# A change to a kernel

A Trainium2 kernel in raw Bass. Each change is traced through the code before it is run; then its result is given, and at the end why.

## The inputs

From the reference program:

~~~python
D_MODEL = 1024
BATCH = 1
SEQ = 512
DEPTH = 1
CHUNK = 64
EPS = 1e-6
A_HEADS = 8
A_HEAD_DIM = 64
A_WIDTH = A_HEADS * A_HEAD_DIM
A_LEFT_CHUNKS = 8
A_MAX_REL = 128
B_HEADS = 8
B_KEY_DIM = 64
B_VAL_DIM = 64
B_KWIDTH = B_HEADS * B_KEY_DIM
B_VWIDTH = B_HEADS * B_VAL_DIM
C_HEADS = 8
C_Q_RANK = 256
C_KV_RANK = 128
C_NOPE = 64
C_ROPE = 32
C_V = 64
C_WIDTH = C_HEADS * C_V
C_QBLOCK = 128
ROPE_BASE = 10000.0
N_BRANCH = 3
BRANCH_WIDTH = 512
D_FF = 4 * D_MODEL
IN_SPLIT_SIZES = (A_WIDTH, A_WIDTH, A_WIDTH,
                  B_KWIDTH, B_KWIDTH, B_VWIDTH, B_VWIDTH,
                  C_Q_RANK, C_KV_RANK, C_ROPE,
                  N_BRANCH * D_MODEL)
IN_COLS = sum(IN_SPLIT_SIZES)
DEPTH_2 = 2
Q_BLOCK = 128
N_MIXERS = 2
SB_HEADS = 16
SB_HEAD_DIM = D_MODEL // SB_HEADS
DIFF_HEADS = 8
DIFF_HEAD_DIM = D_MODEL // (2 * DIFF_HEADS)
DIFF_V_DIM = 2 * DIFF_HEAD_DIM
ROPE_THETA = 500000.0
ROT_DIM = DIFF_HEAD_DIM // 4
D_FF_2 = -(-8 * D_MODEL // (3 * 256)) * 256
def setup_inputs(seed=0):
    out = dict(first_inputs(seed))
    for name, value in second_inputs(seed + 1).items():
        if name != "x":
            out[name + "_2"] = value
    return out
def setup_inputs(seed=0):
    import zlib
    import numpy as np
    out = dict(_drawn_inputs(seed))
    spreads = {}
    factors = {'rel_bias': 3.809,
     'mla_q_norm_g': 8.0,
     'mla_kv_norm_g': 7.627,
     'attn_norm_2': 3.023,
     'q_norm_2': 8.0,
     'k_norm_2': 8.0,
     'lambda_q1_2': 4.648,
     'lambda_k1_2': 3.596,
     'lambda_q2_2': 3.644,
     'lambda_k2_2': 8.0,
     'sub_norm_2': 28.834,
     'ffn_norm_2': 3.21}
    for name, (base, spread) in spreads.items():
        noise = np.random.default_rng([zlib.crc32(name.encode()), seed]).standard_normal(out[name].shape)
        drawn = base * np.exp(spread * noise) if base else spread * noise
        out[name] = __import__('jax').numpy.asarray(drawn.astype(out[name].dtype))
    for name, factor in factors.items():
        out[name] = (out[name] * factor).astype(out[name].dtype)
    return out
~~~

## The kernel

This version passes the check below. Parts that the changes do not touch are left out, as marked.

~~~python
from contextlib import ExitStack
import numpy as np
import concourse.bass as bass
from concourse import mybir
ALU = mybir.AluOpType
ACT = mybir.ActivationFunctionType
F32 = mybir.dt.float32
F32R = mybir.dt.float32r
U32 = mybir.dt.uint32
I32 = mybir.dt.int32
AX = mybir.AxisListType.X
P = 128
T = 512
# ... lines 14 to 85 left out
def interleave(main, side, ratio, ahead=True):
    owed, m, s = 0.0, True, True
    while m or s:
        rest = []
        if m:
            t = next(main, None)
            m = t is not None
            if m:
                products, rest = t
                yield products, []
                if not ahead:
                    yield [], rest
                    rest = []
        owed += ratio
        while s and (owed >= 1 or not m):
            owed -= 1
            t = next(side, None)
            s = t is not None
            if s:
                yield t, rest
                rest = []
        yield [], rest
class Unit:
    def __init__(self, kind, w, k0, nk, c0, ncol, src, ev, **arg):
        self.kind, self.w, self.k0, self.nk, self.c0, self.ncol = kind, w, k0, nk, c0, ncol
        self.src, self.ev, self.arg = src, ev, arg
        self.n = ncol // P if kind == "rows" else 4
        self.chunks, self.banks = [], []
        self.done, self.act, self.dve, self.scaled = ([0] * self.n for _ in range(4))
        self.sig = self.tile = 0
# ... lines 116 to 122 left out
def rows(w, k0, nk, c0, ncol, src, ev, **arg):
    return Unit("rows", w, k0, nk, c0, ncol, src, ev, **arg)
# ... lines 125 to 147 stand in the diff
        self.g, self.P2, self.P1 = g, ((0, 1, 2), (0, 1, 2, 3))[g], ((3, 4), (4, 5))[g]
        self.PT = (("F8",) * 4, ("F8", "F0") * 2)[g]
    def X(self, i):
# ... lines 151 to 153 left out
    def i(self, i):
        return 16 * self.g + i + 1
# ... lines 156 to 167 left out
class Plan:
    def __init__(self):
        self.steps, self.chunks, self.later, self.brought, self.lows = [], [], [], set(), []
        self.banks, self.turn, self.ups = (0, 1, 2, 3), 0, []
        self.make()
        self.count()
    def add(self, *step):
        self.steps.append(step)
# ... lines 176 to 187 left out
    def low(self):
        out, self.lows = self.lows, []
        return out
# ... lines 191 to 220 left out
        if u.ev in ("bq", "bg"):
            self.defer(1, "ev2", u)
        return steps
    def heads(self, u):
# ... lines 225 to 231 left out
    def dense(self, units, more=None):
        n = 0
        for u in units:
            self.place(u)
            if u.kind == "rows":
                pieces = [(0, j * u.nk + k, j * u.nk + k + 2) for j in range(u.n) for k in range(0, u.nk, 2)]
            else:
                pieces = [(i, a, a + 2) for i in range(4) for a in range(0, 8, 2)]
            for piece in pieces:
                tick = self.low() + self.due() + (more or {}).get(n, [])
                n += 1
                if u.kind == "rows" and piece[2] % u.nk == 0:
                    tick += self.ready(u, piece[2] // u.nk - 1)
                if u.kind == "cols" and piece[2] == 8:
                    tick += self.split(u.chunks[piece[0]] + 2)
                    if piece[0] == 3:
                        tick.append(("ev", u))
                        if u.ev == "dq":
                            self.heads(u)
                yield [("mm", u, *piece)], tick
        rest = self.due(True)
        if rest:
            yield [], rest
    def run(self, ticks):
        for t in ticks:
# ... lines 257 to 263 stand in the diff
            yield [("df", d, n)]
            if n >= 8 and n % 4 == 0:
# ... lines 266 to 271 left out
    def hgrn(self):
        for _ in range(7):
# ... lines 274 to 279 left out
        ends = []
# ... lines 281 to 308 left out
        for _ in range(4):
# ... lines 310 to 314 left out
        second, a = steps(1), ATTN["C0"]
# ... lines 316 to 328 left out
    def out(self, w, k0, nk, src, norm=None, **arg):
        ncol = 1024 // nk
        return [rows(w, k0, nk, c0, ncol, src, "out", m=c0 // P, norm=norm, **arg) for c0 in range(0, D, ncol)]
# ... lines 332 to 338 stand in the diff
        uB += [rows(win, 0, 8, 3072 + j * P, P, h0, "bg", j=j, wk=4 + j) for j in range(4)]
        uF = [cols(win, 2560, 512, h0, "vcopy", to="F0"), cols(win, 2048, 512, h0, "bf")]
        uGA = self.gate_up(0, "yA")
        uC = [cols(win, 3584, 416, h0, "c")]
# ... lines 343 to 352 left out
        for idx, ff, e, norm in ((0, ff2a, 4, 4), (1, ff2b, 6, None)):
            for c in range(6):
                up, k0, nj, f = [], max(4 * c - 2, 0), 4 if c else 2, 8 + 6 * idx + c
                self.f_tile.append(tile)
                for j in range(nj):
                    c0, wk = (k0 + j) * P, (k0 + j) % 8
                    gate = rows(("w_gate_2", idx), 0, 8, c0, P, ("h", e), "fgate", wk=wk)
# ... lines 360 to 376 left out
        self.uA, self.uB, self.uF, self.uGA, self.uC, self.uGB, self.uGC, self.uO = uA, uB, uF, uGA, uC, uGB, uGC, uO
# ... lines 378 to 402 left out
                more[5] = [("column", v)]
            return more
# ... lines 405 to 416 stand in the diff
        self.run(self.dense(uF[1:]))
        self.banks = (0, 1)
        recurrence = list(self.hgrn())
        self.run(interleave(self.dense(uGA, {i: [("bf", uF[1], i)] for i in range(4)}), iter(recurrence[:-4]), 49 / 48, False))
# ... lines 421 to 461 left out
    def count(self):
        mm = act = dve = sig = xp = scaled = 0
        self.chunk_done = [0] * len(self.chunks)
        self.x_added = {}
        for step in self.steps:
            if step[0] == "mm":
                _, u, i, a, b = step
# ... lines 469 to 471 left out
                if u.kind == "cols" and i < 3 and b == 8:
                    mm += 1
                    self.chunk_done[u.chunks[i]] = mm
                if u.kind == "cols" and i == 3 and a >= 4:
                    mm += 2
                    u.done[a - 4], u.done[a - 3] = mm - 1, mm
                    self.chunk_done[u.chunks[3]] = mm
# ... lines 479 to 490 stand in the diff
                    elif u.ev in ("vcopy", "c", "dq"):
                        act, dve = act + j % 2, dve + 1 - j % 2
                    elif u.ev == "fgate":
# ... lines 494 to 503 left out
            elif step[0] == "bf":
                _, u, i = step
# ... lines 506 to 512 left out
        self.x_at = {}
        for e, units in (("out", self.uO), ("fin", self.ff1[7][1]), ("S", self.uoS[1]), ("F", self.ff2a[5][1]),
                         ("D", self.uoD[1]), ("E", self.ff2b[5][1])):
            for u in units:
                for j in range(u.n):
                    self.x_at[e, u.arg["m"] + j] = u.dve[j]
# ... lines 519 to 532 stand in the diff
    yb_h yb_l
    c_n c_u c_t c_tc c_rp c_qs c_qa c_qp c_kt c_kta c_ktd c_ks c_ka c_kd c_kp
    sb_z sb_m sb_e sb_l sb_p sb_sp sb_u sb_w sb_ws sb_o sb_yh sb_yl
    dn_tb dn_q dn_s dn_r dn_o dn_p dt_t dt_a""".split()
class Once:
    def __init__(self, e, S):
        self.e, self.S, self.seen = e, S, {}
    def wait_ge(self, name, n):
        if n > self.seen.get(name, 0):
            self.seen[name] = n
            self.e.wait_ge(self.S[name], n)
class Memory:
    def __init__(self, nc, ctx):
        def sb(n, w, dt=F32):
            return ctx.enter_context(nc.sbuf_tensor(n, [P, w], dt))
        self.x = sb("x", 8 * T)
        self.hh, self.hl = sb("hh", 8 * T, F32R), sb("hl", 8 * T, F32R)
        self.raw = [sb(f"raw{i}", 1024) for i in range(2)]
        self.wh, self.wl = [], []
        for i in range(2):
            self.wh.append(sb(f"wh{i}", 1024, F32R))
            self.wl.append(sb(f"wl{i}", 1024, F32R))
        self.R = [sb(f"R{i}", 2048, F32R) for i in range(4)]
        self.F = {f"F{i}": sb(f"F{i}", 2048) for i in range(9)}
        self.W = [sb(f"W{i}", T) for i in range(9)]
        self.st = sb("st", 22 * 8)
        self.misc, self.pos = sb("misc", 204), sb("posn", 8, I32)
        self.C, self.G = sb("C", NCONST), sb("G", NG)
        self.ps = ctx.enter_context(nc.psum_tensor("ps", [P, 8 * T], F32))
        self.bank = [self.ps[:, i * T:(i + 1) * T] for i in range(8)]
    def const(self, n, w=P):
        return self.C[:, CX[n]:CX[n] + w]
    def gain(self, n, i=0, w=1):
        return self.G[:, GX[n] + i:GX[n] + i + w]
    def f4(self, n):
        return self.F[n][:].rearrange("p (a t) -> p a t", a=4)
    def V(self, i):
        return self.F["F7"][:, i * T:(i + 1) * T]
    def stat(self, i):
        return self.st[:, 8 * (i % 16):8 * (i % 16) + 8]
# ... lines 573 to 605 left out
        s, nk = u.chunks[i] % 2, (u.nk if u.kind == "rows" else 2)
        return [b[s][:, 0:nk * u.ncol].rearrange("p (k c) -> p k c", k=nk) for b in (self.wh, self.wl)]
    def tile(self, src, k):
        ks = slice(k * T, (k + 1) * T)
        if src[0] == "merged":
            ks, i = slice((k % 4) * T, (k % 4 + 1) * T), 2 if k < 4 else 0
            return [self.R[i][:, ks], self.R[i + 1][:, ks]]
        return [b[:, ks] for b in self.pair(src)]
    def pair(self, src):
        name, c = src
        if name == "h":
            return self.hh, self.hl
        n = c % 2 if name == "f" else {"yA": 0, "yB": 1, "yC": 0, "yS0": 0, "yS1": 1, "yD0": 0, "yD1": 1}[name]
        return self.R[2 * n], self.R[2 * n + 1]
# ... lines 620 to 646 left out
    def c_value(self):
        return self.F["F6"][:].rearrange("p (t h d) -> p t h d", t=4, h=8)
# ... lines 649 to 679 left out
def tensor_program(pe, S, B, plan):
    at = Once(pe, S)
    emptied = {}
    ident = B.const("ident")
    def empty(bank):
        for name, n in emptied.get(bank, ()):
            at.wait_ge(name, n)
        return B.bank[bank]
    def transposes(bank, ins, rows=P):
        for i, a in enumerate(ins):
            last = pe.transpose(bank[0:rows, i * P:(i + 1) * P], a, ident)
        return last
# ... lines 692 to 732 left out
    def mm(u, i, a, b):
# ... lines 734 to 737 left out
    def stat(v):
        bank, ones = empty(7), B.const("onesD")
        at.wait_ge("con", 16)
        if v == 0:
            for m in range(0, 8, 2):
                at.wait_ge("n_add", m // 2 + 1)
                last = pe.matmul(bank[:], ones, B.W[m][:], start=m == 0, stop=m == 6)
        else:
            at.wait_ge("n_addp", 6 * v)
            pe.matmul(bank[:], ones, B.W[0][:], start=True, stop=False)
            at.wait_ge("n_sq", 8 * v + 8)
            last = pe.matmul(bank[:], ones, B.W[7][:], start=False, stop=True)
        last.then_inc(S["n_st"], 1)
        emptied[7] = (("n_r", 2 * v + 1),)
        if v == 2:
            bank = empty(6)
            at.wait_ge("fin_add", 6)
            pe.matmul(bank[:], ones, B.fin(0), start=True, stop=False)
            at.wait_ge("fin_sq", 8)
            pe.matmul(bank[:], ones, B.fin(7), start=False, stop=True).then_inc(S["fin_st"], 1)
            emptied[6] = (("fin_t", 1),)
    def column(v):
        bank = empty(6)
        at.wait_ge(*root_ready(H_OF_NORM[v]))
        for tt in range(4):
            last = pe.matmul(bank[:, tt:tt + 1], B.W[8][:, tt * P:(tt + 1) * P], ident[:, 0:1], start=True, stop=True)
# ... lines 764 to 818 stand in the diff
        two = [empty(b), empty(b + 1)]
        uq, uk = plan.ud[d.g][0:2]
        at.wait_ge("dt_a", 4 * uk.arg["at"] + h + 1)
        q, k = B.f4(uq.arg["to"])[:, h, qt * P:(qt + 1) * P], B.f4(uk.arg["to"])[:, h, 0:nk]
        for j in range(2):
            rr = slice(64 * j, 64 * j + 64)
# ... lines 825 to 829 left out
        bank = empty(6)
# ... lines 831 to 833 left out
        emptied[6] = (("df_p", d.i(i)),)
    def diff_product(d, h):
        pt, uv = B.f4(d.PT[h]), plan.ud[d.g][2]
        bank = empty(7)
        at.wait_ge("df_p", d.i(4 * h + 3))
        for kt in range(4):
# ... lines 840 to 843 left out
        emptied[7] = (("df_y", d.h(h)),)
# ... lines 845 to 854 left out
        bank = empty(6)
        at.wait_ge("df_sq", d.h(h))
        pe.matmul(bank[:], B.const("ones128"), B.W[7 + h % 2][:], start=True, stop=True).then_inc(S["df_st"], 1)
        emptied[6] = (("df_ln", 2 * d.h(h) - 1),)
    def h_turn(p):
        bank = empty(6)
# ... lines 861 to 863 left out
        emptied[6] = (("hg_tc", p + 1),)
    def h_decay(tt):
        b = 4 + tt % 2
        bank = empty(b)
# ... lines 868 to 870 left out
        emptied[b] = (("hg_de", tt + 1),)
    def h_exp(p, lv):
        bank = empty(6)
        A = B.const(f"A{lv}" if lv < 7 else "AQ")
# ... lines 875 to 877 left out
        emptied[6] = (("hg_xe", h_made(p, lv)),)
# ... lines 879 to 911 left out
        bank = empty(7)
# ... lines 913 to 930 left out
        emptied[7] = (("hg_d", 2 * p + 1),)
    def h_ms(p):
        bank = empty(6)
        at.wait_ge("hg_sq", p + 1)
        pe.matmul(bank[:], B.const("bd64"), B.V(3), start=True, stop=True).then_inc(S["hg_ms"], 1)
        emptied[6] = (("hg_r", 2 * p + 1),)
    def c_turn(j):
        bank = empty((6, 1)[j % 2])
# ... lines 939 to 945 left out
        bank = empty(b)
# ... lines 947 to 953 left out
        emptied[b] = (("c_qa", 4 * g + tt + 1),)
    def c_heads(g, h, n, name):
        b = (6, 1)[h % 2]
        bank = empty(b)
        src = B.F[name]
        transposes(bank, [src[:, tt * 384 + h * 96:tt * 384 + h * 96 + 96] for tt in range(4)], 96).then_inc(S["c_kt"], 1)
        emptied[b] = (("c_kta" if h % 2 else "c_ktd", 4 * g + 2 * n + h // 2 + 1),)
# ... lines 961 to 966 left out
        bank = empty(b)
# ... lines 968 to 970 left out
        emptied[b] = (("c_ka", 4 * g + tt + 1), ("c_kd", 4 * g + tt + 1))
# ... lines 972 to 1020 left out
        bank = empty(6)
        at.wait_ge("dn_o", 4 * n + 4)
        src = B.F[u.arg["raw"]]
        transposes(bank, [src[:, tt * T + h * P:tt * T + (h + 1) * P] for tt in range(4)]).then_inc(S["dt_t"], 1)
        emptied[6] = (("dt_a", 4 * n + h + 1),)
    todo = {"mm": mm, "stat": stat, "column": column, "at": attn, "df": diff, "df_norm": diff_norm,
            "h_turn": h_turn, "h_decay": h_decay, "h_exp": h_exp, "h_state": h_state, "h_score": h_score,
            "h_out": h_out, "h_ms": h_ms, "c_turn": c_turn, "c_q": c_q, "c_qt": c_qt, "c_kv": c_kv, "c_kt": c_kt,
            "sb": sb, "dt": dt}
# ... lines 1030 to 1032 left out
def scalar_program(act, S, B, plan, load_table):
    at = Once(act, S)
# ... lines 1035 to 1038 left out
        _, _, _, r, rc, _ = B.angles()
# ... lines 1040 to 1047 left out
        (_, _, _, nk, _, ncol), s = plan.chunks[n], n % 2
# ... lines 1049 to 1067 left out
    def root(v):
        to = B.fin_root(0) if v == 2 else B.W[8][:]
# ... lines 1070 to 1073 left out
        act.activation(to, to, ACT.Exp, scale=-0.5).then_inc(S["n_r"], 1)
    def root2():
        t = B.fin_root(1)
        at.wait_ge("fin_t", 2)
        act.activation(t, t, ACT.Ln, bias=eps, scale=1.0).then_inc(S["fin_a"], 1)
        at.wait_ge("fin_a", 1)
        act.activation(t, t, ACT.Exp, scale=-0.5).then_inc(S["fin_a"], 1)
    def merge(m):
        if m >= 4:
            at.wait_ge("mm", plan.uGC[-1].end())
        at.wait_ge("x_add", 8 + m + 1)
        act.copy(B.tile(("merged", 1), m)[0], B.xt(m)).then_inc(S["h_hi"], 1)
    def ev(u, *js):
        if u.ev in ("bq", "bg", "gate", "fgate"):
# ... lines 1088 to 1099 stand in the diff
                act.mul(B.F[to][:, j * T:(j + 1) * T], bank[:], B.column(u.src[1])[:, j:j + 1]).then_inc(S["ev_a"], 1)
            elif u.ev == "c" and j % 2:
                at.wait_ge("n_c", 1)
                at.wait_ge("mm", u.done[j])
                act.mul(B.F["F4"][:, j * 416:(j + 1) * 416], bank[:, 0:416], B.column(0)[:, j:j + 1]).then_inc(S["ev_a"], 1)
            elif u.ev == "relu2":
                n = u.arg["tile"]
                at.wait_ge("ev_d", u.dve[j])
                if n >= 4:
                    at.wait_ge("f_hi", n - 3)
                    at.wait_ge("f_lo", n - 3)
                act.activation(B.W[4 + n % 4][:], B.W[n % 4][:], ACT.Square).then_inc(S["ev_a"], 1)
# ... lines 1112 to 1119 left out
    def ev_low(u, j):
        squares(u.arg["norm"], u.arg["m"] + j)
    def high(u, w):
        js = slice(u.arg["j"] * T, (u.arg["j"] + 1) * T)
        act.copy(B.pair(("f", u.arg["f"]))[0][:, js], B.W[w][:]).then_inc(S["f_hi"], 1)
    def sigmoid(u):
        bank = B.bank[u.banks[0]]
# ... lines 1127 to 1134 left out
                    at.wait_ge("f_lo", u.arg["before"].arg["tile"] + 1)
# ... lines 1136 to 1139 left out
        at.wait_ge("sig", u.sig - 1)
        act.activation(w[:], w[:], ACT.Exp, scale=-1.0).then_inc(S["sig"], 1)
    def bf(u, i):
        k = B.f4("F1")
        if i < 2:
            for n in (2 * i, 2 * i + 1):
                at.wait_ge("bf_m", n + 1)
                act.activation(B.W[4 + n][:], B.W[4 + n][:], ACT.Exp, scale=-1.0).then_inc(S["bf_e"], 1)
                at.wait_ge("bf_e", 2 * n + 1)
                act.activation(B.W[4 + n][:], B.W[4 + n][:], ACT.Ln, bias=one).then_inc(S["bf_e"], 1)
        else:
            for n in (2 * i - 4, 2 * i - 3):
# ... lines 1152 to 1182 stand in the diff
            at.wait_ge("df_y", d.h(h))
            act.copy(B.R[2 * d.g][:, h * T:(h + 1) * T], B.W[7 + h % 2][:]).then_inc(S["df_yh"], 1)
# ... lines 1185 to 1193 left out
    def diff_exp(d, i):
        nk, b, st = (i % 4 + 1) * P, d.X(i), B.two_stats(i)
# ... lines 1196 to 1201 left out
    def diff_copy(d, i):
        h, qt = i // 4, i % 4
# ... lines 1204 to 1209 left out
        src = B.bank[6][:, 0:(qt + 1) * P].rearrange("p (k t) -> p k t", k=qt + 1)
# ... lines 1211 to 1239 left out
        act.activation(w, w, ACT.Exp, scale=-0.5).then_inc(S["hg_r"], 1)
# ... lines 1241 to 1262 left out
    def c_heads(g, h, n, name):
        if h % 2:
# ... lines 1265 to 1268 left out
            act.copy(B.F[name][0:96, h * T:(h + 1) * T], B.bank[(6, 1)[h % 2]][0:96, :]).then_inc(S["c_kta"], 1)
    def c_qt(g, h):
        c_heads(g, h, 0, C_HEADS[g][0])
    def c_kv(g, tt):
# ... lines 1273 to 1278 stand in the diff
        c_heads(g, h, 1, C_HEADS[g][1])
    def sb(g, s):
        for hf in range(2):
            if s < 16:
                v, _, kt = sb_item(g, s)
                w, i, n = B.sb_weights(v, hf), 2 * v + hf, T - kt * P
                at.wait_ge("sb_m", i + 1)
                act.activation(w[:, 0:n], w[:, 0:n], ACT.Exp).then_inc(S["sb_e"], 1)
                at.wait_ge("sb_e", 2 * i + 1)
                act.activation(w[:, 0:n], w[:, 0:n], ACT.Ln, bias=one).then_inc(S["sb_e"], 1)
            if hf == 0 and 1 <= s < 17:
                v, _, kt = sb_item(g, s - 1)
# ... lines 1291 to 1308 left out
        act.activation(s, s, ACT.Ln, bias=eps, scale=1.0 / 64).then_inc(S["dn_r"], 1)
        at.wait_ge("dn_r", 2 * n + 1)
        act.activation(s, s, ACT.Exp, scale=-0.5).then_inc(S["dn_r"], 1)
# ... lines 1312 to 1314 left out
        gain = B.gain("kc") if n % 2 else B.misc_part("qcol")
        act.mul(B.F[u.arg["to"]][:, h * T:(h + 1) * T], B.bank[6][:], gain).then_inc(S["dt_a"], 1)
    todo = {"begin": begin, "late": late, "split": split, "first": first, "root": root, "root2": root2, "merge": merge, "at": attn, "df": diff, "df_norm": diff_norm,
# ... lines 1318 to 1323 left out
def vector_program(dve, S, B, plan):
    at = Once(dve, S)
    x_done = {}
    def low(lo, src, hi, name):
        dve.tensor_tensor(lo, src, hi.bitcast(F32), ALU.subtract).then_inc(S[name], 1)
    def late():
        pf, ang, kk, r, rc, ad = B.angles()
        at.wait_ge("con", 16)
        at.wait_ge("gain", 16)
        at.wait_ge("pos", 16)
        at.wait_ge("n_st", 1)
        dve.tensor_copy(pf, B.pos[:]).then_inc(S["su_d"], 1)
        at.wait_ge("su_d", 1)
        for tt in range(4):
            dve.tensor_scalar(ang[:, tt * 16:(tt + 1) * 16], B.const("invA", 16), pf[:, tt:tt + 1], None, ALU.mult)
# ... lines 1339 to 1344 left out
        dve.tensor_scalar(kk, kk, 12582912.0, None, ALU.add).then_inc(S["su_d"], 1)
        at.wait_ge("su_d", 11)
        dve.tensor_scalar(kk, kk, -12582912.0, None, ALU.add).then_inc(S["su_d"], 1)
# ... lines 1348 to 1382 left out
        (_, _, _, nk, _, ncol), s = plan.chunks[n], n % 2
# ... lines 1384 to 1422 left out
    def scale(u, j, to):
        at.wait_ge(*root_ready(u.src[1]))
        at.wait_ge("mm", u.done[j])
        dve.tensor_tensor(to[:], B.bank[u.banks[j]][:], B.W[8][:], ALU.mult).then_inc(S["ev_s"], 1)
    def ev(u, *js):
        if u.ev == "bf":
# ... lines 1429 to 1440 stand in the diff
                js = slice(u.arg["j"] * T, (u.arg["j"] + 1) * T)
                at.wait_ge(*root_ready(u.src[1]))
                at.wait_ge("mm", u.done[j])
                dve.scalar_tensor_tensor(out=B.F[u.arg["to"]][:, js], in0=bank[:], scalar=0.125, in1=B.W[8][:],
                                         op0=ALU.mult, op1=ALU.mult).then_inc(S["ev_d"], 1)
            elif u.ev in ("vcopy", "dq") and j % 2 == 0:
                to = u.arg["to"] if u.ev == "vcopy" else u.arg["raw"]
                at.wait_ge("n_c", COLUMN_OF[NORM_OF_H[u.src[1]]] + 1)
                at.wait_ge("mm", u.done[j])
                dve.tensor_scalar(B.F[to][:, j * T:(j + 1) * T], bank[:], B.column(u.src[1])[:, j:j + 1], None,
                                  ALU.mult).then_inc(S["ev_d"], 1)
# ... lines 1452 to 1467 left out
                    at.wait_ge("ev_a", plan.tile_unit[n - 4].act[0])
# ... lines 1469 to 1478 left out
                dve.tensor_tensor(w[:], bank[:], w[:], ALU.mult).then_inc(S["ev_d"], 1)
# ... lines 1480 to 1484 left out
                dve.tensor_tensor(w[:], bank[:], w[:], ALU.mult).then_inc(S["ev_d"], 1)
# ... lines 1486 to 1494 left out
        js = slice(u.arg["j"] * T, (u.arg["j"] + 1) * T)
        at.wait_ge("f_hi", u.arg["tile"] + 1)
        low(lo[:, js], w[:], hi[:, js], "f_lo")
    def ev_up(u, j, bank):
        m, gate = u.arg["m"] + j, u.arg["gates"][j]
        w = B.W[gate.arg["at"] % 4]
        to = w[:] if u.arg["n"] else B.xt(m)
        at.wait_ge("sig", gate.sig)
        at.wait_ge("mm", u.done[j])
        dve.tensor_tensor(to, bank[:], w[:], ALU.mult).then_inc(S["ev_d"], 1)
# ... lines 1505 to 1513 left out
        dve.tensor_tensor(B.xt(m), bank[:], before, ALU.add).then_inc(S["ev_d"], 1)
        x_done[m] = ("ev_d", u.dve[j])
    def ev2(u):
        bank, w = B.bank[u.banks[0]], B.W[u.arg["wk"]]
        js = slice(u.arg["j"] * T, (u.arg["j"] + 1) * T)
# ... lines 1519 to 1523 left out
    def bf(u, i):
# ... lines 1525 to 1528 left out
        if i < 2:
            for n in (2 * i, 2 * i + 1):
                at.wait_ge("mm", u.done[n])
                dve.tensor_scalar(B.W[4 + n][:], B.bank[u.banks[n]][:], root[:, n:n + 1], -30.0, ALU.mult,
                                  ALU.max).then_inc(S["bf_m"], 1)
        else:
            at.wait_ge("bf_z", 1)
            for n in (2 * i - 4, 2 * i - 3):
# ... lines 1537 to 1539 left out
                                         op0=ALU.mult, op1=ALU.max).then_inc(S["bf_l"], 1)
                at.wait_ge("bf_l", n + 1)
# ... lines 1542 to 1572 stand in the diff
            bias = B.x[:, h * 256:(h + 1) * 256]
            at.wait_ge("bias", 16)
            if i >= 4:
                at.wait_ge("at_t", a.i(i - 4))
            if nk > 256:
                dve.tensor_scalar(src[:, 0:nk - 256], b[:, 0:nk - 256], B.gain("far", h), None, ALU.add)
            dve.tensor_tensor(src[:, nk - near:nk], b[:, nk - near:nk], bias[:, 256 - near:256],
                              ALU.add).then_inc(S["at_b"], 1)
        else:
            dve.memset(b[0:64, nk - 64:nk], NEG).then_inc(S["at_b"], 1)
# ... lines 1583 to 1593 stand in the diff
        if 2 <= n < 18:
            diff_weights(d, n - 2)
# ... lines 1596 to 1607 left out
        nk, two = (i % 4 + 1) * P, B.two_banks(d.X(i))
# ... lines 1609 to 1612 left out
    def diff_weights(d, i):
        nk, st = (i % 4 + 1) * P, B.two_stats(i)
# ... lines 1615 to 1625 left out
        dve.tensor_copy(B.f4("F2")[:, p, :], B.bank[6][:]).then_inc(S["hg_tc"], 1)
# ... lines 1627 to 1640 left out
        state, _ = B.k_state()
# ... lines 1642 to 1658 left out
        _, Sc = B.k_state()
# ... lines 1660 to 1664 left out
        for hf in range(2):
# ... lines 1666 to 1696 left out
        gain = B.gain("mq", j) if j < 2 else B.gain("mkv")
# ... lines 1698 to 1708 left out
        src = B.bank[(4, 5, 0)[tt % 3]][:].rearrange("p (h d) -> p h d", h=4)
        at.wait_ge("c_ka", 4 * g + tt + 1)
        dve.tensor_copy(B.c_value()[:, tt, 4 * g:4 * g + 4, :], src[:, :, 64:128]).then_inc(S["c_kd"], 1)
    def c_kt(g, h):
        c_heads(g, h, 1, C_HEADS[g][1])
    def sb(g, s):
# ... lines 1715 to 1730 left out
        if 3 <= s:
            v, p, kt = sb_item(g, s - 3)
            if kt == 0:
                ys = slice(p * T, (p + 1) * T)
# ... lines 1735 to 1748 left out
    todo = {"late": late, "late2": late2, "split_low": split_low, "first": first, "root": root, "root2": root2, "xfin": xfin, "column": column,
# ... lines 1750 to 1755 left out
def gpsimd_program(pool, S, B, plan):
    at = Once(pool, S)
    x_done, last, count = {}, ["", 0], {}
    def ran(name):
        count[name] = count.get(name, 0) + 1
        last[:] = name, count[name]
    def alone():
        if last[1]:
            at.wait_ge(*last)
    def begin():
# ... lines 1766 to 1778 stand in the diff
                m = u.arg["m"] + j
                at.wait_ge("ev_d", u.dve[j])
                if m in x_done:
                    at.wait_ge("x_add", x_done[m])
                alone()
                pool.tensor_tensor(B.xt(m), B.xt(m), B.W[u.arg["gates"][j].arg["at"] % 4][:], ALU.add).then_inc(S["x_add"], 1)
                ran("x_add")
                x_done[m] = plan.x_added[u.arg["n"], m]
    def ev_low(u, j):
        if 1 <= u.arg["m"] + j < 7:
            add_squares(u.arg["norm"], u.arg["m"] + j)
    def add_squares(v, m):
        at.wait_ge("n_sq", 8 * v + m + 1)
        alone()
        pool.tensor_tensor(B.W[0][:], B.W[0][:], B.W[m][:], ALU.add).then_inc(S["n_addp"], 1)
        ran("n_addp")
        if v == 2:
            at.wait_ge("fin_sq", m + 1)
            alone()
# ... lines 1798 to 1804 stand in the diff
    def h_weigh(p, lv):
        n = 6 * p + lv - 1
# ... lines 1807 to 1810 left out
        pool.tensor_tensor(B.h_keys(n)[:], B.f4("F2")[:, p, :], B.h_decays(n), ALU.mult).then_inc(S["hg_k"], 1)
# ... lines 1812 to 1832 left out
    def c_rope():
        _, kr, tmp = B.c_parts()
# ... lines 1835 to 1849 left out
               12 * g + 6 * (tt // 2))
    def c_kv(g, tt):
# ... lines 1852 to 1857 stand in the diff
        ran("c_kp")
    def earlier(ap, name):
        alone()
# ... lines 1861 to 1863 left out
    def sb(g, s):
        if 1 <= s < 17 and sb_item(g, s - 1)[2] in (1, 2):
            v, _, kt = sb_item(g, s - 1)
# ... lines 1867 to 1872 left out
        for hf in range(2):
            if s < 16:
                v, _, kt = sb_item(g, s)
                at.wait_ge("sb_l", 2 * v + hf + 1)
                earlier(B.sb_logs(kt, hf)[:, kt * P:(kt + 1) * P], "sb_p")
            if hf == 0 and 1 <= s < 17:
                v, _, kt = sb_item(g, s - 1)
# ... lines 1880 to 1892 left out
    def dn_rope(u):
# ... lines 1894 to 1896 left out
        for tt in range(4):
            at.wait_ge(*plan.freed(u, tt)[0])
# ... lines 1899 to 1905 left out
        pool.tensor_tensor(x1, tmp[0], tmp[1], ALU.subtract).then_inc(S["dn_p"], 1)
        ran("dn_p")
# ... lines 1908 to 1914 stand in the diff
            todo[step[0]](*step[1:])
MLA = [("mla_w_uq", 0, 0, 2, 0, 384), ("mla_w_ukv", 0, 0, 1, 0, 512), ("mla_w_uq", 0, 0, 2, 384, 384),
       ("mla_w_ukv", 0, 0, 1, 512, 512)]
def sync_program(sp, S, B, plan, dram):
    at = Once(sp, S)
    starts, size = [], 0
    for _, _, _, nk, _, ncol in plan.chunks + MLA:
# ... lines 1922 to 1925 left out
    def begin():
# ... lines 1927 to 1931 left out
    def split(n):
        _, _, _, nk, _, ncol = plan.chunks[n]
# ... lines 1934 to 1942 left out
    def late():
# ... lines 1944 to 1946 left out
        sp.dma_start(B.x[:, 0:2048], dram["bias"]).then_inc(S["bias"], 16)
    def latent(g):
        i = len(plan.chunks) + 2 * g
        sp.dma_start(B.F["F8"][:, 0:768], weight(i, 2, 384)).then_inc(S["cw"], 16)
        sp.dma_start(B.F["F8"][:, 768:1280], weight(i + 1, 1, 512)).then_inc(S["cw"], 16)
# ... lines 1952 to 1955 left out
    def c_kt(g, h):
        if g == 0 and h == 3:
            at.wait_ge("c_qs", 4)
# ... lines 1959 to 1965 stand in the diff
        ms = slice((u.arg["m"] + j) * T, (u.arg["m"] + j + 1) * T)
        at.wait_ge("ev_d", u.dve[j])
        sp.dma_start(dram["out"][:, ms], B.x[:, ms]).then_inc(S["out"], 16)
    todo = {"begin": begin, "split": split, "late": late, "c_turn": c_turn, "c_kt": c_kt, "again": again, "ship": ship}
# ... lines 1970 to 1973 left out
def emit(nc, ctx, plan, dram):
    S = {n: ctx.enter_context(nc.semaphore(n)) for n in SEMS}
    B = Memory(nc, ctx)
# ... lines 1977 to 1981 left out
    def _(e):
        tensor_program(e, S, B, plan)
    @block.vector
    def _(e):
        vector_program(e, S, B, plan)
    @block.scalar
    def _(e):
        scalar_program(e, S, B, plan, load_table)
    @block.gpsimd
    def _(e):
        gpsimd_program(e, S, B, plan)
    @block.sync
    def _(e):
# ... lines 1995 to 1997 left out
    for name, idx, k0, nk, c0, ncol in keys:
# ... lines 1999 to 2013 left out
    plan = Plan()
# ... lines 2015 to 2029 left out
~~~

## The check

Each version is built for the chip and then run in the instruction-level simulator with its race detector on. The run must end, and the outputs must be finite and agree with the reference within bounds. A version can fail by a data race, a semaphore race, a deadlock, NaN or inf, wrong values, a read of memory that it has not written, or a refusal by the build. The simulator fills memory that was never written with NaN and refuses most reads of bytes that still belong to an earlier tile. The race detector takes semaphore waits and drains, with what follows from them, as order. Queue order serves between TensorE's matmuls and transposes, except in the row-tile case below; on another engine it does not order a compute instruction's write after an earlier compute instruction's read, whatever the distance. It also counts as data races, when nothing orders them, two engines on one PSUM bank and 32-partition quadrant, reads included; two matmuls from different row tiles of one tiling mode into one bank and quadrant; and two Pool instructions in which different Q7 cores both read or both write the same 16 partitions, the cores being counted from each operand's start partition. A wait on an engine's compute instruction covers its earlier compute instructions. Most reads of SBUF or PSUM bytes last written under another tensor's name are refused, padding included.

## Change 1, to the kernel above

~~~diff
--- before.py
+++ after.py
@@ -125,23 +125,24 @@
 def cols(w, c0, ncol, src, ev, **arg):
     return Unit("cols", w, 0, 8, c0, ncol, src, ev, **arg)
 class Attn:
-    def __init__(self, name, heads, item0, P1, y0=0):
-        self.name, self.heads, self.nt, self.y0 = name, heads, 4 * heads, y0
-        self.item0, self.head0, self.tile0 = item0, item0 // 4, item0 // 8
-        self.X, self.TB, self.P1, self.PT = (4, 5, 0), (6, 1), P1, "F7"
-        self.e, self.w, self.t, self.o = 1, 2, 4, 5
+    def __init__(self, name, heads, item0, X, TB, P1, PT):
+        self.name, self.nt, self.item0 = name, 4 * heads, item0
+        self.X, self.TB, self.P1, self.PT = X, TB, P1, PT
+        self.e, self.w, self.t, self.o = 1, 2, 3, 4
     def i(self, i):
         return self.item0 + i + 1
-    def turned(self, i):
-        return ("at_pa" if i % 2 == 0 else "at_pd"), (self.item0 + i) // 2 + 1
-    def head(self, h):
-        return self.head0 + h + 1
-    def tile(self, y):
-        return self.tile0 + y + 1
+    def pair(self, p):
+        return self.item0 // 8 + p + 1
+    def where(self, i):
+        return i // 8, i % 8 // 2, i % 2
+    def to(self, i):
+        return self.PT[i // 8 % len(self.PT)][i % 2]
+    def ends(self, n):
+        return n // 8 if n % 8 == 7 and 0 <= n < self.nt else None
 ATTN = {
-    "A": Attn("A", 8, 0, (0, 1, 2, 3)),
-    "C0": Attn("C0", 4, 32, (4, 5, 6, 7)),
-    "C1": Attn("C1", 4, 48, (4, 5, 6, 7), 2),
+    "A": Attn("A", 8, 0, (4, 5, 0, 1), (6,), (0, 1, 2, 3), (("F7", "F5"), ("F8", "F1"))),
+    "C0": Attn("C0", 4, 32, (4, 5, 0), (6, 1), (4, 5, 6, 7), (("F7", "F2"),)),
+    "C1": Attn("C1", 4, 48, (4, 5, 0), (6, 1), (4, 5, 6, 7), (("F7", "F2"),)),
 }
 class Diff:
     def __init__(self, g):
@@ -257,7 +258,7 @@
             for part in t:
                 self.steps.extend(part)
     def attn(self, a):
-        for n in range(a.nt + a.o + 1):
+        for n in range(a.nt + a.o + 2):
             yield [("at", a, n)]
     def diff(self, d):
         for n in range(23):
@@ -332,7 +333,7 @@
     def make(self):
         win, win2a, win2b = ("w_in", 0), ("w_in_2", 0), ("w_in_2", 1)
         h0, h1 = ("h", 0), ("merged", 1)
-        uA = [rows(win, 0, 8, j * P, P, h0, "qsplit", to=("F0", "F1"), j=j) for j in range(4)]
+        uA = [rows(win, 0, 8, j * P, P, h0, "qcopy", to="F0", j=j) for j in range(4)]
         uA += [rows(win, 0, 8, 512 + j * P, P, h0, "kcopy", to="F2", j=j) for j in range(4)]
         uA += [cols(win, 1024, 512, h0, "vcopy", to="F3")]
         uB = [rows(win, 0, 8, 1536 + j * P, P, h0, "bq", j=j, wk=4 + j) for j in range(4)]
@@ -405,12 +406,11 @@
         self.add("begin")
         self.steps += self.split(0) + self.low() + [("first", m) for m in range(6)]
         self.steps += self.split(1) + self.low() + [("first", m) for m in (6, 7)]
-        self.add("zero", "F0", "F1")
         self.run(self.dense(uA[:8], roots(0, True) | {6: [("late",)], 9: [("late2",)]}))
         self.banks = (0, 1, 6, 7)
         self.run(self.dense(uA[8:]))
         self.banks = (2, 3)
-        self.run(interleave(self.dense(uB), self.attn(ATTN["A"]), 37 / 32))
+        self.run(interleave(self.dense(uB), self.attn(ATTN["A"]), 38 / 32))
         self.banks = (0, 1, 2, 3)
         self.run(self.dense(uF[:1]))
         self.banks = (4, 5, 6, 7)
@@ -479,12 +479,12 @@
             elif step[0] == "ev":
                 u = step[1]
                 for j in step[2:] or range(u.n):
-                    if u.ev in ("qsplit", "bq", "bg", "gate", "fgate", "fup"):
+                    if u.ev in ("bq", "bg", "gate", "fgate", "fup"):
                         scaled += 1
                         u.scaled[j] = scaled
                     if u.ev == "relu2":
                         act, dve = act + 1, dve + 1
-                    elif u.ev in ("qsplit", "bq", "bg", "gate"):
+                    elif u.ev in ("bq", "bg", "gate"):
                         act += 1
                     elif u.ev == "bf":
                         pass
@@ -519,14 +519,14 @@
     def freed(self, u, j):
         if u.ev == "gate":
             return (("ev_s", u.scaled[j]),)
-        if u.ev == "qsplit" or (u.ev in ("vcopy", "c", "dq") and j % 2):
+        if u.ev in ("vcopy", "c", "dq") and j % 2:
             return (("ev_a", u.act[j]),)
         return (("ev_d", u.dve[j]),)
 SEMS = """pos gain con con2 x0 x1 x2 x3 bias xr0 xr1 xr2 xr3 cw out raw0 raw1
-    w_hi w_lo mm ev_a ev_d ev_s sig f_hi f_lo x_add zero
+    w_hi w_lo mm ev_a ev_d ev_s sig f_hi f_lo x_add
     su_d su_a su_p n_sq n_add n_addp n_st n_r n_ct n_c h_hi h_lo
     fin_sq fin_add fin_st fin_t fin_a fin_x
-    at_s at_b at_m at_e at_r at_w at_t at_pa at_pd at_o at_yh at_yl
+    at_s at_b at_m at_e at_r at_w at_t at_p at_o at_yh at_yl
     df_s df_b df_m df_e df_r df_c df_w df_t df_p df_o df_sq df_st df_ln df_y df_yh df_yl
     bf_z bf_m bf_e bf_l bf_k
     hg_t hg_tc hg_ds hg_de hg_dk hg_z hg_xs hg_xe hg_k hg_q hg_s hg_c hg_u hg_st hg_tq hg_o hg_sq hg_ms hg_r hg_d
@@ -764,55 +764,56 @@
         last.then_inc(S["n_ct"], 1)
         emptied[6] = (("n_c", COLUMN_OF[v] + 1),)
     def attn_scores(a, i):
-        h, qt = i // 4, i % 4
+        p, qt, hf = a.where(i)
         nk, qs = (qt + 1) * P, slice(qt * P, (qt + 1) * P)
+        b = a.X[i % len(a.X)]
+        bank = empty(b)
         if a.name == "A":
-            at.wait_ge("zero", 2)
-            for name, n in plan.freed(plan.uA[h // 2], 0) + plan.freed(plan.uA[4 + h // 2], 0):
+            for name, n in plan.freed(plan.uA[p], 0) + plan.freed(plan.uA[4 + p], 0):
                 at.wait_ge(name, n)
-            q, k = B.f4(f"F{h % 2}")[:, h // 2, :], B.f4("F2")[:, h // 2, :]
+            rr = slice(64 * hf, 64 * hf + 64)
+            q, k = B.f4("F0")[rr, p, :], B.f4("F2")[rr, p, :]
         else:
-            g = int(a.name[1])
+            g, h = int(a.name[1]), 2 * p + hf
             at.wait_ge("c_kta" if h % 2 else "c_ktd", 4 * g + 3 + h // 2)
             q, k = (B.F[f][0:96, h * T:(h + 1) * T] for f in C_HEADS[g])
-        b = a.X[i % 3]
-        bank = empty(b)
         pe.matmul(bank[:, 0:nk], q[:, qs], k[:, 0:nk], start=True, stop=True).then_inc(S["at_s"], 1)
         emptied[b] = (("at_b" if a.name == "A" else "at_e", a.i(i)),)
     def attn_turn(a, i):
-        qt = i % 4
-        b = a.TB[i % 2]
+        b = a.TB[i % len(a.TB)]
         bank = empty(b)
-        p = B.W[a.P1[i % 4]]
+        w = B.W[a.P1[i % 4]]
         at.wait_ge("at_w", a.i(i))
-        transposes(bank, [p[:, kt * P:(kt + 1) * P] for kt in range(qt + 1)]).then_inc(S["at_t"], 1)
-        emptied[b] = (a.turned(i),)
-    def attn_product(a, h):
-        pt = B.f4(a.PT)
-        y = h // 2
-        if h % 2 == 0:
-            empty(7)
-        r0 = 64 * (h % 2)
-        at.wait_ge(*a.turned(4 * h + 2))
-        at.wait_ge(*a.turned(4 * h + 3))
+        transposes(bank, [w[:, kt * P:(kt + 1) * P] for kt in range(a.where(i)[1] + 1)]).then_inc(S["at_t"], 1)
+        emptied[b] = (("at_p", a.i(i)),)
+    def attn_product(a, p):
+        bank = empty(7)
+        at.wait_ge("at_p", a.i(8 * p + 7))
         for kt in range(4):
-            if a.name == "A":
-                v = B.f4("F3")[:, kt, h * 64:(h + 1) * 64]
-                at.wait_ge(*plan.freed(plan.uA[8], kt)[0])
-            else:
-                g = int(a.name[1])
-                v = B.c_value()[:, kt, 4 * g + h, :]
-                at.wait_ge("c_kd", 4 * g + 4)
-            last = pe.matmul(B.bank[7][r0:r0 + 64, kt * P:T], v, pt[:, kt, kt * P:T], start=kt == 0, stop=kt == 3)
+            for hf in range(2):
+                if a.name == "A":
+                    v = B.f4("F3")[:, kt, p * P + 64 * hf:p * P + 64 * hf + 64]
+                    at.wait_ge(*plan.freed(plan.uA[8], kt)[0])
+                else:
+                    g = int(a.name[1])
+                    v = B.c_value()[:, kt, 4 * g + 2 * p + hf, :]
+                    at.wait_ge("c_kd", 4 * g + 4)
+                last = pe.matmul(bank[64 * hf:64 * hf + 64, kt * P:T], v, B.f4(a.to(8 * p + hf))[:, kt, kt * P:T],
+                                 start=kt == 0, stop=kt == 3, skip_group_check=True)
         last.then_inc(S["at_o"], 1)
-        emptied[7] = (("at_yh", a.tile(y)), ("at_yl", a.tile(y)))
+        emptied[7] = (("at_yh", a.pair(p)), ("at_yl", a.pair(p)))
     def attn(a, n):
         if n < a.nt:
-            attn_scores(a, n)
-        if (n - a.o) % 4 == 3 and 0 <= n - a.o < a.nt:
-            attn_product(a, (n - a.o) // 4)
+            if a.name != "A":
+                attn_scores(a, n)
+            elif n % 2 == 0:
+                attn_scores(a, n)
+                attn_scores(a, n + 1)
         if 0 <= n - a.t < a.nt:
             attn_turn(a, n - a.t)
+        p = a.ends(n - a.o)
+        if p is not None:
+            attn_product(a, p)
     def diff_scores(d, i):
         h, qt = i // 4, i % 4
         nk, b = (qt + 1) * P, d.X(i)
@@ -1088,12 +1089,7 @@
             return sigmoid(u)
         for j in js or range(u.n):
             bank = B.bank[u.banks[j]]
-            if u.ev == "qsplit":
-                js = slice(u.arg["j"] * T, (u.arg["j"] + 1) * T)
-                at.wait_ge("ev_s", u.scaled[j])
-                act.copy(B.F[u.arg["to"][0]][0:64, js], bank[0:64, :])
-                act.copy(B.F[u.arg["to"][1]][64:128, js], bank[64:128, :]).then_inc(S["ev_a"], 1)
-            elif u.ev in ("vcopy", "dq") and j % 2:
+            if u.ev in ("vcopy", "dq") and j % 2:
                 to = u.arg["to"] if u.ev == "vcopy" else u.arg["raw"]
                 at.wait_ge("n_c", COLUMN_OF[NORM_OF_H[u.src[1]]] + 1)
                 at.wait_ge("mm", u.done[j])
@@ -1152,31 +1148,30 @@
                 at.wait_ge("ev_d", u.dve[n])
                 act.activation(k[:, n, :], k[:, n, :], ACT.Exp, scale=-1.0).then_inc(S["bf_k"], 1)
     def attn(a, n):
-        if (n - a.o) % 8 == 7 and 0 <= n - a.o < a.nt:
-            h = (n - a.o) // 4
-            y = a.y0 + h // 2
-            at.wait_ge("at_o", a.head(h))
-            act.copy(B.R[0][:, y * T:(y + 1) * T], B.bank[7][:]).then_inc(S["at_yh"], 1)
-        i = n - a.t
-        if 0 <= i < a.nt and i % 2 == 0:
-            turned(a, i)
         i = n - a.e
         if 0 <= i < a.nt:
-            nk, p, st = (i % 4 + 1) * P, B.W[a.P1[i % 4]], B.stat(i)
-            src = p if a.name == "A" else B.bank[a.X[i % 3]]
+            nk, w, st = (a.where(i)[1] + 1) * P, B.W[a.P1[i % 4]], B.stat(i)
+            src = w if a.name == "A" else B.bank[a.X[i % len(a.X)]]
             if i >= 4:
                 at.wait_ge("at_t", a.i(i - 4))
             at.wait_ge("at_m", a.i(i))
-            act.activation(p[:, 0:nk], src[:, 0:nk], ACT.Exp, bias=st[:, 0:1],
+            act.activation(w[:, 0:nk], src[:, 0:nk], ACT.Exp, bias=st[:, 0:1],
                            accum_out=st[:, 1:2]).then_inc(S["at_e"], 1)
+        if 0 <= n - a.t < a.nt:
+            turned(a, n - a.t)
+        p = a.ends(n - a.o - 1)
+        if p is not None:
+            y = a.pair(p) - 1
+            ys = slice(y % 4 * T, (y % 4 + 1) * T)
+            at.wait_ge("at_o", y + 1)
+            act.copy(B.R[0][:, ys], B.bank[7][:]).then_inc(S["at_yh"], 1)
     def turned(a, i):
-        h, qt = i // 4, i % 4
-        if h:
-            at.wait_ge("at_o", a.head(h - 1))
+        p, qt, _ = a.where(i)
+        at.wait_ge("at_o", a.pair(p) - len(a.PT))
         at.wait_ge("at_t", a.i(i))
-        dst = B.f4(a.PT)[:, 0:qt + 1, qt * P:(qt + 1) * P]
-        src = B.bank[a.TB[i % 2]][:, 0:(qt + 1) * P].rearrange("p (k t) -> p k t", k=qt + 1)
-        act.copy(dst, src).then_inc(S["at_pa"], 1)
+        dst = B.f4(a.to(i))[:, 0:qt + 1, qt * P:(qt + 1) * P]
+        src = B.bank[a.TB[i % len(a.TB)]][:, 0:(qt + 1) * P].rearrange("p (k t) -> p k t", k=qt + 1)
+        act.copy(dst, src).then_inc(S["at_p"], 1)
     def diff(d, n):
         if n >= 10 and n % 4 == 2:
             h = n // 4 - 2
@@ -1273,6 +1268,7 @@
         at.wait_ge("c_ks", 4 * g + tt + 1)
         if g:
             at.wait_ge("c_kt", 8 * g)
+            at.wait_ge("at_o", ATTN["C0"].pair(1))
         src = B.bank[(4, 5, 0)[tt % 3]][:].rearrange("p (h d) -> p h d", h=4)
         act.copy(B.c_heads("F2", tt)[:, :, 0:64], src[:, :, 0:64]).then_inc(S["c_ka"], 1)
     def c_kt(g, h):
@@ -1429,12 +1425,13 @@
             return
         for j in js or range(u.n):
             bank = B.bank[u.banks[j]]
-            if u.ev in ("qsplit", "bq", "bg"):
+            if u.ev in ("bq", "bg"):
                 scale(u, j, bank)
             elif u.ev == "qcopy":
                 js = slice(u.arg["j"] * T, (u.arg["j"] + 1) * T)
                 at.wait_ge(*root_ready(u.src[1]))
-                at.wait_ge("ev_d", plan.x_at["out", 7])
+                if u.src == ("h", 3):
+                    at.wait_ge("ev_d", plan.x_at["out", 7])
                 at.wait_ge("mm", u.done[j])
                 dve.tensor_tensor(B.F[u.arg["to"]][:, js], bank[:], B.W[8][:], ALU.mult).then_inc(S["ev_d"], 1)
             elif u.ev == "kcopy":
@@ -1542,31 +1539,22 @@
                 dve.scalar_tensor_tensor(out=k[:, n, :], in0=bank[:], scalar=root[:, n:n + 1], in1=nlf[:, n, :],
                                          op0=ALU.mult, op1=ALU.add).then_inc(S["ev_d"], 1)
     def attn(a, n):
-        if (n - a.o - 1) % 8 == 7 and 0 <= n - a.o - 1 < a.nt:
-            h = (n - a.o - 1) // 4
-            ys = slice((a.y0 + h // 2) * T, (a.y0 + h // 2 + 1) * T)
-            at.wait_ge("at_yh", a.tile(h // 2))
-            low(B.R[1][:, ys], B.bank[7][:], B.R[0][:, ys], "at_yl")
-        i = n - a.t
-        if 0 <= i < a.nt and i % 2:
-            turned(a, i)
         i = n - a.e
         if 0 <= i < a.nt:
             masked(a, i)
         i = n - a.w
         if 0 <= i < a.nt:
             weights(a, i)
-    def turned(a, i):
-        h, qt = i // 4, i % 4
-        if h:
-            at.wait_ge("at_o", a.head(h - 1))
-        at.wait_ge("at_t", a.i(i))
-        dst = B.f4(a.PT)[:, 0:qt + 1, qt * P:(qt + 1) * P]
-        src = B.bank[a.TB[i % 2]][:, 0:(qt + 1) * P].rearrange("p (k t) -> p k t", k=qt + 1)
-        dve.tensor_copy(dst, src).then_inc(S["at_pd"], 1)
+        p = a.ends(n - a.o - 2)
+        if p is not None:
+            y = a.pair(p) - 1
+            ys = slice(y % 4 * T, (y % 4 + 1) * T)
+            at.wait_ge("at_yh", y + 1)
+            low(B.R[1][:, ys], B.bank[7][:], B.R[0][:, ys], "at_yl")
     def masked(a, i):
-        h, nk = i // 4, (i % 4 + 1) * P
-        src = b = B.bank[a.X[i % 3]]
+        p, qt, hf = a.where(i)
+        h, nk = 2 * p + hf, (qt + 1) * P
+        src = b = B.bank[a.X[i % len(a.X)]]
         at.wait_ge("at_s", a.i(i))
         if a.name == "A":
             src, near = B.W[a.P1[i % 4]], min(nk, 256)
@@ -1583,11 +1571,11 @@
         at.wait_ge("at_b", a.i(i))
         dve.tensor_reduce(B.stat(i)[:, 0:1], src[:, 0:nk], AX, ALU.max, negate=True).then_inc(S["at_m"], 1)
     def weights(a, i):
-        nk, p, st = (i % 4 + 1) * P, B.W[a.P1[i % 4]], B.stat(i)
+        nk, w, st = (a.where(i)[1] + 1) * P, B.W[a.P1[i % 4]], B.stat(i)
         at.wait_ge("at_e", a.i(i))
         dve.reciprocal(st[:, 2:3], st[:, 1:2]).then_inc(S["at_r"], 1)
         at.wait_ge("at_r", a.i(i))
-        dve.tensor_scalar(p[:, 0:nk], p[:, 0:nk], st[:, 2:3], None, ALU.mult).then_inc(S["at_w"], 1)
+        dve.tensor_scalar(w[:, 0:nk], w[:, 0:nk], st[:, 2:3], None, ALU.mult).then_inc(S["at_w"], 1)
     def diff(d, n):
         if 1 <= n < 17:
             diff_masked(d, n - 1)
@@ -1766,13 +1754,6 @@
         at.wait_ge("gain", 16)
         pool.tensor_copy(B.stat(0)[:, 2:3], B.G[:, 0:1]).then_inc(S["su_p"], 1)
         ran("su_p")
-    def zero(even, odd):
-        alone()
-        pool.memset(B.F[even][64:128, :], 0.0).then_inc(S["zero"], 1)
-        ran("zero")
-        alone()
-        pool.memset(B.F[odd][0:64, :], 0.0).then_inc(S["zero"], 1)
-        ran("zero")
     def ev(u, *js):
         for j in js or range(u.n):
             if u.ev == "up" and u.arg["n"]:
@@ -1798,7 +1779,7 @@
             pool.tensor_tensor(B.fin(0), B.fin(0), B.fin(m), ALU.add).then_inc(S["fin_add"], 1)
             ran("fin_add")
     def h_zero():
-        at.wait_ge("at_o", ATTN["A"].head(7))
+        at.wait_ge("at_o", ATTN["A"].pair(3))
         alone()
         pool.memset(B.F["F3"][:, 1024:2048], 0.0).then_inc(S["hg_z"], 1)
         ran("hg_z")
@@ -1852,6 +1833,8 @@
         _, kr, _ = B.c_parts()
         at.wait_ge("c_rp", 6)
         at.wait_ge("c_kt", 8 * g)
+        if g:
+            at.wait_ge("at_o", ATTN["C0"].pair(1))
         alone()
         pool.tensor_copy(B.c_heads("F2", tt)[:, :, 64:96],
                          kr[:, tt, :].unsqueeze(1).to_broadcast([P, 4, 32])).then_inc(S["c_kp"], 1)
@@ -1908,7 +1891,7 @@
         alone()
         pool.tensor_tensor(x2, tmp[2], tmp[3], ALU.add).then_inc(S["dn_p"], 1)
         ran("dn_p")
-    todo = {"begin": begin, "zero": zero, "ev": ev, "ev_low": ev_low, "h_zero": h_zero, "h_weigh": h_weigh, "c_rope": c_rope,
+    todo = {"begin": begin, "ev": ev, "ev_low": ev_low, "h_zero": h_zero, "h_weigh": h_weigh, "c_rope": c_rope,
             "c_q": c_q, "c_kv": c_kv, "sb": sb, "dn_tables": dn_tables, "dn_rope": dn_rope}
     for step in plan.steps:
         if step[0] in todo:
@@ -1959,7 +1942,7 @@
             at.wait_ge("c_ks", 4)
             latent(1)
     def again(i):
-        at.wait_ge("at_o", ATTN["C1"].head(3))
+        at.wait_ge("at_o", ATTN["C1"].pair(1))
         sp.dma_start(B.F[f"F{i // 2}"][:, 1024 * (i % 2):1024 * (i % 2 + 1)],
                      dram["x"][:, i * 1024:(i + 1) * 1024]).then_inc(S[f"xr{i}"], 16)
     def ship(u, j):
~~~

### Trace

1. Hunks in diff order.
 - `Attn`: items run in head pairs. `where(i)` gives pair, query tile and half. A takes X banks 4,5,0,1, TB bank 6 and PT F7/F5 and F8/F1. C0 and C1 keep X 4,5,0 and TB 6,1, with PT F7/F2. Lags become e=1, w=2, t=3, o=4.
 - `Plan.attn` range is `nt+o+2`. `uA` q units become `qcopy` to F0. The `zero` step goes, and the ratio becomes 38/32.
 - `count`, `freed` and `SEMS` drop `qsplit` and `zero`; `at_pa`/`at_pd` merge into `at_p`.
 - Tensor: A scores use 64-row slices. The product writes both halves of bank 7 for each pair.
 - Scalar: does all turns, and `c_kv` gains an `at_o` wait. Vector: loses its turns, and the `x_at` wait in `qcopy` becomes conditional. Pool: loses `zero`, and `h_zero` and `c_kv` wait on `at_o`. Sync: `again` waits on `pair(1)`.

2. Numbering. A pairs are 0/8+1..4, C0 (item0 32) gives 5,6, and C1 (48) gives 7,8. `at_o` increments once per product: 4+2+2=8. `h_zero` waits for 4, `again` for 8, `c_kv(1)` for 6. The copy uses `y % 4`: A 0..3, C0 0,1, C1 2,3, which are the columns of R[0] that the old `y0` gave. Counts agree.

3. Trip count. A's last product is at n=31+4=35, its copy at 36 and its low at 37. `range(32+4+2)` ends at 37, and 38/32 matches 38 trips. The old range with o=5 was also nt+6, so C keeps 22 trips.

4. Could A scores deadlock, being issued two at a time? At even n, the scores for n+1 use bank X[(n+1)%4], and `emptied` names `at_b` for item n-3. The vector engine does `masked(n-3)` in trip n-2. Item 0 uses bank 4, item 1 bank 5, item 2 bank 0, item 3 bank 1, item 4 bank 4 after item 0's `at_b`. No wait points forward.

5. Remaining waits at a middle trip n. The exp of n-1 waits `at_t` of item n-5, turned by PE at n-2. PE's turn of n-3 waits `at_w` of n-3, produced by vector trip n-1, and with one TB bank also `at_p` of n-4, produced by scalar at n-1. Scalar's turn n-3 waits for PE's `at_t` in the same trip. Product p at n=8p+11 waits `at_p` of 8p+7, copied at scalar trip 8p+10. All point backward.

6. Row tiles. `rr = slice(64*hf, ...)` makes row tiles at 0 and 64, which may run together. Do they meet in one bank? i%4 in {0,2} is half 0, banks 4 and 0; {1,3} is half 1, banks 5 and 1. They never share. Each reuse follows `at_b`, whose vector reader waited on `at_s`. `at_s` increments per matmul; the Trainium skill, on TensorE, states that matmuls complete in program order even when tiles run concurrently, so the count of i+1 names item i.
 Operands q and k both start at partition 64 for half 1, which matches the row tile.

7. Values of q. F0 holds head 2p in rows 0-63 and 2p+1 in rows 64-127, and the contraction covers one half, so the zero padding is not needed. `qcopy` multiplies by W[8] after `root_ready`. The 0.125 sits in the branch beside it, whose output is scaled by 0.125 and W[8]. `freed` for `qcopy` returns `ev_d`, which its write increments. The bias uses `h = 2p+hf`. Consistent.

8. The conditional wait `if u.src == ("h", 3)`: for A the src is ("h",0), and a wait on `x_at["out",7]` there would never be met, so the guard is needed. Other `qcopy` units are in left-out lines.

9. The product: halves at partitions 0-63 and 64-127 of bank 7, K=128, so column tiles of one row tile. kt=0 covers all 512 columns with start. The Trainium skill on PSUM clears bits per bank and written quadrant, so half 1's start leaves quadrants 0-1 alone. Later kt accumulate over kt*P:T. PT blocks read: kt, columns from kt*P; written: blocks 0..qt at column tile qt. Every read block has qt>=kt, so nothing unwritten is read.

10. PT reuse. `turned` waits `at_o >= pair(p) - len(PT)`: p=0 gives -1 (no wait), p=2 gives 1, p=3 gives 2. For C0 p=0 it gives 4, p=1 gives 5. At A's p=2 and p=3 and at C0's p=1 the wait covers the last reader of that buffer.

11. New use of F1, F5, F8 and their next writers. `bf` rewrites F1 from vector and scalar. Vector's last `low` waited `at_yh` 4, after `at_o` 4; scalar's copy waited `at_o` 4 itself. F1 is ordered. The removed `zero` writes were F0 and F1's only special ones. F0's next writer is `vcopy`, on vector and scalar: vector has seen `at_s` 32, and scalar `at_o` 4. F8's next printed writer is `latent(0)` by DMA; the wait in front of it is left out. Whether `bq`/`bg` outputs land in F5 during A is also left out (`ev2` body).

12. Bank 7: copy waits `at_o`, low waits `at_yh`, and `emptied[7]` names both. Two engines never read it at once. Bank 6 previously held `uA[8]` output, handled through `empty`. `uB` runs in banks 2,3, disjoint from 4,5,0,1,6,7. Scalar reads bank 6 alone.

13. C and F2. PT for odd halves is F2, which also holds `c_heads("F2", tt)`, read by the `c_kt` transposes. C0's first F2 write is `turned(1)`, after `at_t` for item 1. If all four `c_kt(0, h)` precede C0 in the plan, PE's in-order transposes are covered by that `at_t`. That order is in left-out lines.

14. Going the other way, `c_kv(1)` writes F2 from scalar and Pool. Both now wait `at_o` 6, the end of C0, which closes the overwrite. Could that wait hang? Scalar must have C0's steps before `c_kv(1)`. `second, a = steps(1), ATTN["C0"]` hints at interleaving of the second group's steps with C0; the loop itself is left out. If `c_kv(1)` came before C0's last scalar turn, scalar would block and `at_o` could not reach 6. No printed line puts it there. C1's F2 writes follow its own `c_kt` by the same PE order as in step 13.

15. C scores: bank X[i%3] waits `at_e` of i-3, scalar trip n-2. TB alternates 6,1 on `at_p` of i-2. V slices use `4*g + 2*p + hf`, matching the old `4*g + h`. Semaphore names removed have no printed remaining use.

16. Weighing. No printed line gives a fault. The riskiest new access is the F2 write by C0's turns against the next group's key copies; `at.wait_ge("at_o", ATTN["C0"].pair(1))` on both writers closes the overwrite. The residual risk is that this wait stands too early in the unseen interleaving and hangs, then an unseen user of F5 or F8. The forecast is that the version passes.

Verdict before the run: it passes the check (chance of passing: 71 in 100).

### Result

The version failed with a data race.

~~~text
RaceCondition: Single-core race (core 0)
WRITE(st) without proper synchronization with prior op WRITE(st) which is Pool instruction #5, but this WRITE is only synchronized with Pool instructions through #4.
Prior Instruction I-19039 :  PL TensorCopy wait:S[gain]>=16 out=[dt.float32@st_set+2:[[176, 128], [1, 1]]] in=[dt.float32@G_set:[[359, 128], [1, 1]]]  update:S[su_p]++1
Current Instruction I-11879 : DVE Reciprocal wait:S[at_e]>=1 out=[dt.float32@st_set+2:[[176, 128], [1, 1]]] in=[dt.float32@st_set+1:[[176, 128], [1, 1]]]  update:S[at_r]++1
~~~

## Trying a fix

The message names two writes of `st` column 2: Pool's TensorCopy in `begin`, Pool instruction #5, which raises `su_p`, and Vector's Reciprocal, the first one in `weights`, which raises `at_r`. Vector is synchronized with Pool only through #4. Both address `B.stat(0)[:, 2:3]`. Before the change, Pool ran `zero` after `begin`, and `attn_scores` waited `zero` for 2. Vector's wait on `at_s` then carried Pool's copy along. The change removed `zero`; the chain now comes from Tensor and Scalar, through `at_s` and `at_e`, without `begin`. A repair can supply Vector with an order after that copy. `su_p` is raised by it already, and `begin` is printed whole, so its count is 1. Waiting in `weights`, the first conflicting writer, needs no new semaphore. No other printed access relied on `zero` for that slot.

~~~diff
--- before.py
+++ after.py
@@ -1574,4 +1574,5 @@
         nk, w, st = (a.where(i)[1] + 1) * P, B.W[a.P1[i % 4]], B.stat(i)
         at.wait_ge("at_e", a.i(i))
+        at.wait_ge("su_p", 1)
         dve.reciprocal(st[:, 2:3], st[:, 1:2]).then_inc(S["at_r"], 1)
         at.wait_ge("at_r", a.i(i))
~~~

The wait for `su_p` at 1 puts Vector's first Reciprocal after Pool's copy, and later Vector writes follow it. `begin` waits only for `gain`, so no cycle arises, and `Once` emits the wait one time. Any later increment of `su_p` comes from Pool after the counted one. The remaining risk is a second fault behind this one: a left-out user of F5 or F8, or the new `at_o` waits before group 1's keys. That risk is moderate. Chance of passing: 77 in 100.

The patched version passed the check.

The run confirms that the one wait on `su_p` removes the race and that no second fault was hidden behind it; the patched version was not run on a chip. It cures the fault with no more order than needed: Vector's first Reciprocal now follows Pool's copy. No part of the change is lost. The same wait in `masked`, ahead of `tensor_reduce`, would also serve. That any later increment of `su_p` comes from Pool is a guess at left-out lines. One sentence before the run was too wide: the `tensor_scalar` in `weights` reads the same column and had its order after Pool's copy through `zero` as well. It follows the Reciprocal and its `at_r` wait, so the same new wait covers it.

## Why change 1 failed

The deciding rule comes from the check: a wait on an engine's compute instruction covers its earlier compute instructions, so deleting `at.wait_ge("zero", 2)` also deleted the order after Pool's copy. The `gain` wait of `late` orders Vector after a DMA, not after that copy. The Trainium skill's architecture page agrees that engines synchronize only through semaphores.

On a chip a late copy would overwrite the softmax reciprocal; whether Pool could be that late is not run, so harm is unclear.

The trace in hindsight. Step 1 recorded that `zero` goes, yet the order lost with its wait was never listed. Step 7 said "the zero padding is not needed", and step 11 said "The removed `zero` writes were F0 and F1's only special ones". Both treated the memsets as data alone. Step 15 looked for leftover uses of deleted semaphore names, which cannot show a lost order. No step visited `B.stat`.

The printed code was enough to raise the question: the context directly above the deleted `def zero` is Pool's write to `B.stat(0)[:, 2:3]`, and `weights` writes `st[:, 2:3]` with `B.stat(i)` at i = 0. Asking which Vector wait covers that Pool copy would have found no printed one after the removal.

Step 16 therefore named the wrong riskiest access, and its "No printed line gives a fault" passed over the deleted wait, which is printed. The patched version keeps the F2 waits whose hang it feared, and passes.

To carry over. When a change removes an instruction and the wait on its semaphore, list every earlier instruction of that engine which the wait also covered, and check that each still has an order against later conflicting accesses to its bytes, small setup or warm-up writes included.
